# Transformer blocks: mixer, FFN, routed experts, then mLSTM-attention stage

A Trainium2 kernel in Tile, and a series of changes to it. Each change is traced through the code, then its result is given.

The kernel holds 256 tokens of width 1024 and runs two stages; in the first, a mixer is followed by a dense FFN or by eight experts ranked by load, with capacities from 256 down to 64. Weights stream by DMA into `wraw` slots. Most products split fp32 operands into `hi` and `lo` parts and sum three matmuls in PSUM; the small experts multiply fp32 directly. `gather` builds one-hot matrices on VectorE, collects an expert's tokens on TensorE and keeps `ohT` and `gs` to scatter and scale the result into `z`. PSUM is eight banks under tags "a", "b" and "c" with 4, 2 and 2 banks. The framework orders engines from tile accesses, and a slot passes on when all accesses to its tile are done.

## The kernel

This version passes the check below. Parts that the changes do not touch are left out, as marked.

~~~python
import math
from contextlib import ExitStack, contextmanager
import numpy as np
import concourse.bass as bass
import concourse.tile as tile
from concourse import mybir
from concourse.bass import ds
F32 = mybir.dt.float32
F32R = mybir.dt.float32r
BF = mybir.dt.bfloat16
I32 = mybir.dt.int32
AF = mybir.ActivationFunctionType
ALU = mybir.AluOpType
AX = mybir.AxisListType.X
PSUM = bass.MemoryType.PSUM
P = 128
T = 256
D = 1024
DEPTH = 2
ALPHA = (2.0 * DEPTH) ** 0.25
NEG = -1e30
CAPS = [256, 128, 128, 128, 128, 64, 64, 64]
FF = 2816
FE = 3584
NE = 8
# ... lines 26 to 100 left out
COL_AT = {}
def _columns(inp):
    parts, off = [], 0
    def add(name, v):
        nonlocal off
        parts.append(v)
        COL_AT[name] = off
        off += v.shape[1]
    def vec(name, v):
        add(name, np.ascontiguousarray(np.asarray(v).reshape(-1, P).T))
# ... lines 111 to 132 left out
class Kern:
    def __init__(self, ctx, tc, A, out, dump=None, upto=None):
        self.ctx, self.tc, self.nc, self.A, self.out = ctx, tc, tc.nc, A, out
        self.dump = dump or (lambda *a: None)
        self.upto = upto
        e = ctx.enter_context
        self.cst = e(tc.tile_pool(name="cst", bufs=1))
        self.sm = e(tc.tile_pool(name="sm", bufs=4))
        self.ps = e(tc.tile_pool(name="ps", bufs=1, space=PSUM))
    @contextmanager
    def phase(self, name, nraw, nhl, nx, nrow):
        self.nraw, self.nhl, self.nx, self.nrow = nraw, nhl, nx, nrow
        with self.tc.tile_pool(name="wp" + name, bufs=1) as self.wp, self.tc.tile_pool(name="big" + name, bufs=1) as self.big:
            yield
    def bank(self, tag, name):
        bufs = {"a": 4, "b": 2, "c": 2}[tag]
        return self.ps.tile([P, 512], F32, name=name, tag=tag, bufs=bufs)
    def small(self, shape, name, dt=F32):
        return self.sm.tile(shape, dt, name=name, tag=name)
    def C(self, name):
        which, o, n = CONST_AT[name]
        return (self.const2 if which else self.const)[:, o:o + n]
    def col(self, name, k, n=1):
        o = COL_AT[name] + k
        return self.cols[:, o:o + n]
    def wraw(self, src, k, n, rows=None):
        t = self.wp.tile([P, 2048], F32, name="wraw", tag="wraw", bufs=self.nraw)
        v = t[:, :k * n].rearrange("p (k n) -> p k n", n=n)
        self.nc.sync.dma_start(v, src)
        return v
    def wsplit(self, raw, k, n):
        nc = self.nc
        hi = self.wp.tile([P, 2048], F32R, name="whi", tag="whi", bufs=self.nhl)[:, :k * n].rearrange("p (k n) -> p k n", n=n)
        lo = self.wp.tile([P, 2048], F32R, name="wlo", tag="wlo", bufs=self.nhl)[:, :k * n].rearrange("p (k n) -> p k n", n=n)
        step = max(1, 1024 // n)
        for a in range(0, k, step):
            b = min(k, a + step)
            nc.scalar.activation(hi[:, a:b], raw[:, a:b], AF.Copy)
            nc.vector.tensor_sub(lo[:, a:b], raw[:, a:b], hi[:, a:b])
        return hi, lo
    def wload(self, w2d, k0, kn, c0, n):
        src = w2d[k0 * P:(k0 + kn) * P, c0:c0 + n].rearrange("(k p) n -> p k n", p=P)
        raw = self.wraw(src, kn, n)
        return self.wsplit(raw, kn, n)
    def mm3(self, ps, ahi, alo, bhi, blo, start, stop):
        mm = self.nc.tensor.matmul
        mm(ps, ahi, bhi, start=start, stop=False)
        mm(ps, ahi, blo, start=False, stop=False)
        mm(ps, alo, bhi, start=False, stop=stop)
    def split(self, hi, lo, src, hi_engine="act"):
        if hi_engine == "act":
            self.nc.scalar.activation(hi, src, AF.Copy)
        else:
            self.nc.vector.tensor_copy(hi, src)
        self.nc.vector.tensor_sub(lo, src, hi)
    def rsqrt(self, v, n, name, pool=None):
# ... lines 189 to 191 left out
        else:
            y, t = pool.tile([P, n], F32, name=name + "_y"), pool.tile([P, n], F32, name=name + "_t")
# ... lines 194 to 200 left out
    def row(self, v, n=1024):
        t = self.big.tile([P, n], F32, name="row", tag=f"row{n}", bufs=self.nrow if n == 1024 else 1)
        self.nc.gpsimd.dma_start(t, bass.AP(tensor=v.tensor, offset=v.offset, ap=[[0, P], [1, n]]))
        return t
    def setup(self):
        nc, A = self.nc, self.A
        self.x_in = self.xp.tile([P, 2, D], F32, name="xin", tag="z", bufs=2)
        for t in range(2):
            nc.sync.dma_start(self.x_in[:, t], A["x"][0, t * P:(t + 1) * P])
        self.const = self.cst.tile(list(CONST.shape), F32, name="const")
        _, o, n = CONST_AT["ident"]
        nc.scalar.dma_start(self.const[:, o:o + n], A["consts"][:, o:o + n])
        self.cols = self.cst.tile(list(A["cols"].shape), F32, name="cols")
        nc.scalar.dma_start(self.cols, A["cols"])
        nc.scalar.dma_start(self.const[:, n:], A["consts"][:, n:])
        self.wr = self.cst.tile([P, 8, 8], F32, name="wr")
        nc.scalar.dma_start(self.wr, A["w_router"][0].rearrange("(k p) e -> p k e", p=P))
        self.ident = self.C("ident")
        self.ones = self.cst.tile([P, P], F32, name="ones")
        nc.vector.memset(self.ones, 1.0)
        self.om = self.cst.tile([P, P], F32, name="om")
        nc.vector.memset(self.om, 1.0 / 512)
        self.identb = self.cst.tile([P, P], BF, name="identb")
        nc.vector.tensor_copy(self.identb, self.ident)
        self.mb = self.cst.tile([P, 2, P], BF, name="mb")
        nc.vector.tensor_copy(self.mb[:, 0], self.C("m_le"))
        nc.vector.tensor_copy(self.mb[:, 1], self.C("m_ge"))
    def ln_hat(self, z, xhat):
        nc = self.nc
        st = self.small([P, 2, 6], "ln_st")
        for s in range(2):
            nc.vector.bn_stats(st[:, s], z[:, s * 512:(s + 1) * 512])
        mv = self.small([P, 2], "ln_mv")
        nc.vector.bn_aggr(mv, st)
        v = self.small([P, 1], "ln_v")
        nc.vector.tensor_scalar(v, mv[:, 1:2], 1e-5, None, op0=ALU.add)
        r = self.rsqrt(v, 1, "ln")
        nc.vector.tensor_scalar(xhat, z, mv[:, 0:1], r, op0=ALU.subtract, op1=ALU.mult)
    def to_T(self, xhat, gcol, bcol, keep=False):
        nc = self.nc
        hi = self.big.tile([P, 8, T], F32R, name="xhi", tag="xhi", bufs=self.nx)
        lo = self.big.tile([P, 8, T], F32R, name="xlo", tag="xlo", bufs=self.nx)
        full = self.keep_pool.tile([P, 8, T], F32, name="xfull") if keep else None
        for j in range(4):
# ... lines 245 to 249 left out
            f = full[:, 2 * j:2 * j + 2] if keep else self.big.tile([P, 2, T], F32, name="xTf", tag="xTf")
# ... lines 251 to 257 left out
    def affine_rows(self, h, g, b):
        nc = self.nc
        gr, br = self.row(g), self.row(b)
        for t in range(2):
            nc.vector.tensor_mul(h[:, t], h[:, t], gr)
            nc.vector.tensor_add(h[:, t], h[:, t], br)
    def wstat(self, ps, hi, lo, xhi, xlo, kk, k, start, stop, cols):
        mm = self.nc.tensor.matmul
        mm(ps, hi[:, kk, cols], xhi[:, k], start=start, stop=False)
        mm(ps, hi[:, kk, cols], xlo[:, k], start=False, stop=False)
        mm(ps, lo[:, kk, cols], xhi[:, k], start=False, stop=stop)
    def gemm_T(self, w2d, c0, n, xhi, xlo, evict, tag="a"):
        for p0 in range(0, n, 256):
            pn = min(256, n - p0)
            hi, lo = self.wload(w2d, 0, 8, c0 + p0, pn)
            pt = self.bank(tag, "gT")
            for bb in range(pn // P):
                ps = pt[:, bb * 256:(bb + 1) * 256]
                for k in range(8):
                    self.wstat(ps, hi, lo, xhi, xlo, k, k, k == 0, k == 7, slice(bb * P, (bb + 1) * P))
                evict(p0 // P + bb, ps)
    def gemm_tok(self, w2d, c0, n, xhi, xlo, evict, tag="a", K=8):
        pts = [self.bank(tag, "gk") for _ in range(2)]
        per = 2048 // n
# ... lines 282 to 292 left out
    def ln_T(self, z, g, b, gname, bname, keep=False, T_=True):
        for t in range(2):
            self.ln_hat(z[:, t], z[:, t])
        r = (None, None, None)
        if T_:
            r = self.to_T(z, lambda k: self.col(gname, k), lambda k: self.col(bname, k), keep)
        self.affine_rows(z, g, b)
        return r
    def first(self):
# ... lines 302 to 305 left out
        for i in range(DEPTH):
            mhi, mlo = self.mixer(i, hi, lo)
            z = self.xp.tile([P, 2, D], F32, name="z1", tag="z", bufs=2)
# ... lines 309 to 311 left out
            for n in range(2):
                def ev(t, ps, n=n):
                    nc.vector.tensor_add(z[:, t, n * 512:(n + 1) * 512], ps, h[:, t, n * 512:(n + 1) * 512])
                self.gemm_tok(A["w_out"][i], n * 512, 512, mhi, mlo, ev)
            h = z
            with tc.tile_pool(name=f"route{i}", bufs=1) as self.keep_pool:
# ... lines 318 to 320 left out
            z = self.xp.tile([P, 2, D], F32, name="z2", tag="z", bufs=2)
# ... lines 322 to 332 left out
    def mixer(self, i, hi, lo):
        nc, A, tc = self.nc, self.A, self.tc
        w = A["w_in"][i]
        mhi = self.big.tile([P, 8, T], F32R, name="mhi", tag="xhi", bufs=2)
        mlo = self.big.tile([P, 8, T], F32R, name="mlo", tag="xlo", bufs=2)
        with tc.tile_pool(name=f"mix{i}", bufs=1) as mp:
            bias = mp.tile([P, 2, 8, 128], F32, name="bias")
# ... lines 340 to 343 left out
            sig = mp.tile([P, 4, T], F32, name="sig")
            u = mp.tile([P, 4, T + 30], F32, name="u", tag="u")
            nc.gpsimd.memset(u, 0.0)
            q = mp.tile([P, 4, T], F32, name="q")
            k = mp.tile([P, 4, T], F32, name="k")
            vb = mp.tile([P, 4, 512], F32, name="vb")
            vrow = mp.tile([P, 512], F32, name="vrow")
# ... lines 351 to 353 left out
            self.gemm_T(w, 512, 512, hi, lo, lambda b, ps: nc.scalar.activation(
                sig[:, b], ps, AF.Sigmoid, bias=bcol(4 + b)))
            self.gemm_T(w, 0, 512, hi, lo, lambda b, ps: nc.vector.scalar_tensor_tensor(
                u[:, b, 15:15 + T], ps, bcol(b), sig[:, b], op0=ALU.add, op1=ALU.mult))
            y = mp.tile([P, 4, T], F32, name="y")
            for b in range(4):
                cw = lambda j: self.col(f"conv_w{i}", b * 31 + j)
                nc.vector.tensor_scalar(y[:, b], u[:, b, 0:T], cw(0), self.col(f"conv_b{i}", b),
                                        op0=ALU.mult, op1=ALU.add)
                for j in range(1, 31):
                    nc.vector.scalar_tensor_tensor(y[:, b], u[:, b, j:j + T], cw(j), y[:, b],
                                                   op0=ALU.mult, op1=ALU.add)
            self.gemm_T(w, 1024, 512, hi, lo, lambda b, ps: nc.vector.tensor_scalar(
                q[:, b].rearrange("p (j r c) -> p r j c", j=4, r=4), ps.rearrange("p (r j c) -> p r j c", r=4, j=4),
                bcol(8 + b), 0.125, op0=ALU.add, op1=ALU.mult))
            self.gemm_T(w, 1536, 512, hi, lo, lambda b, ps: nc.scalar.activation(
                k[:, b], ps, AF.Identity, bias=bcol(12 + b)))
            v = mp.tile([P, 2, 512], F32, name="v", tag="sig")
            self.gemm_tok(w, 2048, 512, hi, lo, lambda t, ps: nc.vector.tensor_add(v[:, t], ps, vrow))
            for j in range(4):
                b0 = min(max(j * 16 - 8, 0), 32)
                for ii in range(4):
                    nc.scalar.dma_start(vb[ii * 32:(ii + 1) * 32, j],
                                        v[(ii % 2) * 64 + b0:(ii % 2) * 64 + b0 + 32, ii // 2])
            pm = self.bank("b", "pm")
            for b in range(4):
# ... lines 380 to 382 left out
            sq = mp.tile([P, 4, T], F32, name="sq", tag="u")
# ... lines 384 to 387 left out
            var = mp.tile([P, T], F32, name="var")
# ... lines 389 to 391 left out
            for b in range(4):
                nc.scalar.activation(sq[:, b], y[:, b], AF.Silu, bias=self.col(f"conv_ln_b{i}", b),
                                     scale=self.col(f"conv_ln_g{i}", b))
            self.split(mhi[:, :4], mlo[:, :4], sq)
            self.dump(f"convT{i}", sq)
            for jp in range(2):
                s = mp.tile([P, 8, 128], F32, name="s", bufs=2)
                sv = s.rearrange("p (h two) k -> p two h k", two=2)
                bv_ = bias[:, jp].rearrange("p (h two) k -> p two h k", two=2)
                for hh in range(2):
                    pt = self.bank("a", "sc")
                    for h4 in range(4):
                        h = h4 * 2 + hh
                        pr = slice(hh * 64, hh * 64 + 64)
                        for jj in range(2):
                            j = jp * 2 + jj
                            b0 = min(max(j * 16 - 8, 0), 32)
                            qv = q[pr, h // 2, j * 64:(j + 1) * 64]
                            kv = k[pr, h // 2].rearrange("p (r c) -> p r c", r=4)[:, :, b0:b0 + 32]
                            nc.tensor.matmul(pt[jj * 64:(jj + 1) * 64, h4 * P:(h4 + 1) * P], qv, kv,
                                             start=True, stop=True)
                    nc.vector.tensor_add(sv[:, hh], pt.rearrange("p (h k) -> p h k", h=4), bv_[:, hh])
                mx = self.small([P, 8], "amx")
                nc.vector.tensor_reduce(mx, s, axis=AX, op=ALU.max, negate=True)
                sums = self.small([P, 8], "asum")
                for h in range(8):
                    nc.scalar.activation(s[:, h], s[:, h], AF.Exp, bias=mx[:, h:h + 1], accum_out=sums[:, h:h + 1])
                nc.vector.reciprocal(sums, sums)
                nc.vector.tensor_mul(s, s, sums[:, :, None].to_broadcast([P, 8, 128]))
                pT = mp.tile([P, 8, P], F32, name="pT")
# ... lines 422 to 433 left out
                for b in range(4):
                    src = po[:, b * P:(b + 1) * P].rearrange("p (j r c) -> p r j c", j=2, r=4)
                    dst = lambda tl: tl[:, 4 + b].rearrange("p (r j c) -> p r j c", r=4, j=4)[:, :, jp * 2:jp * 2 + 2]
                    nc.scalar.activation(dst(mhi), src, AF.Copy)
                    nc.vector.tensor_sub(dst(mlo), src, dst(mhi))
# ... lines 439 to 441 left out
    def ple(self, i, hi, lo, h, z):
        nc, A, tc = self.nc, self.A, self.tc
        with tc.tile_pool(name=f"ple{i}", bufs=1) as pp:
            pt_in = pp.tile([P, 2, 256], F32, name="p_in")
# ... lines 446 to 450 left out
            phi = pp.tile([P, 2, T], F32R, name="phi")
            plo = pp.tile([P, 2, T], F32R, name="plo")
            self.split(phi.rearrange("p k t -> p (k t)"), plo.rearrange("p k t -> p (k t)"), pt)
            e = pp.tile([P, 2, D], F32, name="e")
            gb = self.row(A["ple_gate_b"][i])
            for n in range(2):
                sl = slice(n * 512, (n + 1) * 512)
                def ev(t, ps):
                    nc.vector.tensor_add(e[:, t, sl], ps, gb[:, sl])
                    nc.scalar.activation(e[:, t, sl], e[:, t, sl], AF.Sigmoid)
                self.gemm_tok(A["ple_gate_w"][i], n * 512, 512, hi, lo, ev)
                def ev2(t, ps):
                    nc.vector.tensor_mul(e[:, t, sl], ps, e[:, t, sl])
                    nc.vector.scalar_tensor_tensor(z[:, t, sl], h[:, t, sl], ALPHA, e[:, t, sl],
                                                   op0=ALU.mult, op1=ALU.add)
                self.gemm_tok(A["ple_w"][i], n * 512, 512, phi, plo, ev2, K=2)
    def ffn_pass(self, pool, w1, w3, w2, hi, lo, nff, evict):
        nc = self.nc
        acc = [[self.bank("a", "acc") for _ in range(2)] for _ in range(2)]
        nchunk = nff // 256
        prev = None
        def down(c, ghi, glo, b0):
            whi, wlo = self.wsplit(self.wraw(w2(c * 2, 2), 2, 1024), 2, 1024)
            for kk in range(2):
                f = c * 2 + kk
                for t in range(2):
                    for n in range(2):
                        self.mm3(acc[t][n], ghi[:, b0 + kk, t * P:(t + 1) * P], glo[:, b0 + kk, t * P:(t + 1) * P],
                                 whi[:, kk, n * 512:(n + 1) * 512], wlo[:, kk, n * 512:(n + 1) * 512],
                                 start=(f == 0), stop=(f == nff // P - 1))
        for c in range(nchunk):
            ws = [self.wsplit(self.wraw(w(c * 256, 256), 8, 256), 8, 256) for w in (w1, w3)]
            if c % 2 == 0:
                ghi = pool.tile([P, 4, T], F32R, name="ghi", bufs=2)
                glo = pool.tile([P, 4, T], F32R, name="glo", bufs=2)
            for bb in range(2):
                b = c % 2 * 2 + bb
                pt = self.bank("b", "hps")
                for m in range(2):
                    for k in range(8):
                        wh, wl = ws[m]
                        self.wstat(pt[:, m * 256:(m + 1) * 256], wh, wl, hi, lo, k, k, k == 0, k == 7,
                                   slice(bb * P, (bb + 1) * P))
                s = pool.tile([P, T], F32, name="silu", bufs=2)
                nc.scalar.activation(s, pt[:, :256], AF.Silu)
                g = pool.tile([P, T], F32, name="gg", bufs=2)
                nc.vector.tensor_mul(g, s, pt[:, 256:])
                self.split(ghi[:, b], glo[:, b], g)
            if prev is not None:
                down(*prev)
            prev = (c, ghi, glo, c % 2 * 2)
        down(*prev)
        for t in range(2):
            for n in range(2):
                evict(t, n, acc[t][n])
    def ffn(self, hi, lo, z):
        nc, A = self.nc, self.A
        with self.tc.tile_pool(name="ffn", bufs=1) as pool:
            def up(w):
                return lambda c0, n: w[0][:, c0:c0 + n].rearrange("(k p) n -> p k n", p=P)
            def w2(f, kn):
                return A["ffn_w2"][0][f * P:(f + kn) * P].rearrange("(k p) n -> p k n", p=P)
            def ev(t, n, ps):
                sl = slice(n * 512, (n + 1) * 512)
                nc.vector.tensor_add(z[:, t, sl], z[:, t, sl], ps)
            self.ffn_pass(pool, up(A["ffn_w1"]), up(A["ffn_w3"]), w2, hi, lo, FF, ev)
    def router(self, full):
        nc = self.nc
        rt = self.keep_pool
        lg = rt.tile([P, 2, 8], F32, name="lg")
# ... lines 521 to 525 left out
        V = nc.vector
        lt8 = self.C("lt8").rearrange("p (a b) -> p a b", a=8)
        eid = self.C("eid")
        c1 = rt.tile([P, 2, 8, 8], F32, name="c1")
        c2 = rt.tile([P, 2, 8, 8], F32, name="c2")
        rank = rt.tile([P, 2, 8], F32, name="rank")
# ... lines 532 to 538 left out
        sel = rt.tile([P, 2, 8], F32, name="sel")
# ... lines 540 to 548 left out
        place = rt.tile([P, 2, 8], F32, name="place")
        V.scalar_tensor_tensor(place, pt[:, :16].rearrange("p (t e) -> p t e", t=2), 1.0, sel, op0=ALU.add, op1=ALU.mult)
        cnt = rt.tile([P, 8], F32, name="cnt")
        V.tensor_copy(cnt, pt[:, 16:24])
        d1 = rt.tile([P, 8, 8], F32, name="d1")
        d2 = rt.tile([P, 8, 8], F32, name="d2")
# ... lines 555 to 559 left out
        at = rt.tile([P, 8], F32, name="at")
        V.tensor_reduce(at, d1, axis=AX, op=ALU.add)
        oh = rt.tile([P, 8, 8], F32, name="oh")
        V.tensor_tensor(oh, at[:, None, :].to_broadcast([P, 8, 8]), eid[:, :, None].to_broadcast([P, 8, 8]), op=ALU.is_equal)
        V.tensor_mul(d1, oh, eid[:, None, :].to_broadcast([P, 8, 8]))
        ordf = rt.tile([P, 8], F32, name="ordf")
        V.tensor_reduce(ordf, d1, axis=AX, op=ALU.add)
        ordi = rt.tile([P, 8], I32, name="ordi")
# ... lines 568 to 570 left out
        cs = rt.tile([P, 8], F32, name="cs")
        V.tensor_reduce(cs, d2, axis=AX, op=ALU.add)
        V.tensor_sub(cs, cs, self.C("caps"))
        ovf = rt.tile([P, 1], F32, name="ovf")
        V.tensor_reduce(ovf, cs, axis=AX, op=ALU.max)
        V.tensor_scalar(ovf, ovf, 0.0, None, op0=ALU.max)
        self.ovi = self.cst.tile([P, 1], I32, name="ovi")
        V.tensor_copy(self.ovi, ovf)
        v1 = rt.tile([P, 2], F32, name="v1")
        V.tensor_reduce(v1, lg, axis=AX, op=ALU.max)
        m1 = rt.tile([P, 2, 8], F32, name="m1")
        m2 = rt.tile([P, 2, 8], F32, name="m2")
        V.tensor_scalar(m1, rank, 0.0, None, op0=ALU.is_equal)
        V.tensor_scalar(m2, rank, 1.0, None, op0=ALU.is_equal)
        lm = rt.tile([P, 2, 8], F32, name="lm")
        V.tensor_mul(lm, lg, m2)
        v2 = rt.tile([P, 2], F32, name="v2")
# ... lines 588 to 596 left out
        self.place = self.cst.tile([P, 2, 8], F32, name="places")
        self.gate = self.cst.tile([P, 2, 8], F32, name="gates")
# ... lines 599 to 606 left out
    def moe(self, _, h, z):
        nc, A, tc = self.nc, self.A, self.tc
        self.h, self.z = h, z
        with tc.tile_pool(name="moe", bufs=1) as mp:
            self.mp = mp
            for p in range(8):
                self.expert(p, 0, CAPS[p])
            ov = nc.values_load(self.ovi[0:1, 0:1], min_val=0, max_val=256)
            with tc.If(ov > 0):
                for p in (1, 2, 5, 6):
                    self.expert(p, CAPS[p], 128)
    def w_up(self, name, p, c0, n, k0=0, kn=8):
        w = self.A[name][0]
        return w[ds(self.ex[p], 1), k0 * P:(k0 + kn) * P, c0:c0 + n].rearrange("o (k p) n -> p (o k) n", p=P)
    def w_down(self, p, f, kn):
        return self.A["moe_w2"][0][ds(self.ex[p], 1), f * P:(f + kn) * P].rearrange("o (k p) n -> p (o k) n", p=P)
    def gather(self, p, s0, cap):
        nc, mp = self.nc, self.mp
        wide = max(cap, P)
        oh = mp.tile([P, 2, 256], F32, name="oh", bufs=2)[:, :, :wide]
        iota = self.C("iota2") if cap == 64 else self.C("iota")[:, s0:s0 + cap]
        for t in range(2):
            nc.vector.tensor_scalar(oh[:, t], iota, self.place[:, t, p:p + 1], None, op0=ALU.is_equal)
        if cap == 64:
            xs = mp.tile([P, 8, 64], F32, name="xs", bufs=2)
        else:
            xh = self.big.tile([P, 8, T], F32R, name="xeh", tag="xhi", bufs=2)[:, :, :cap]
            xl = self.big.tile([P, 8, T], F32R, name="xel", tag="xlo", bufs=2)[:, :, :cap]
        per = 512 // cap
        for j in range(8 // per):
            pt = self.bank("c", "pg")
            for jj in range(per):
                k = j * per + jj
                for t in range(2):
                    nc.tensor.matmul(pt[:, jj * cap:(jj + 1) * cap], self.h[:, t, k * P:(k + 1) * P], oh[:, t, :cap],
                                     start=(t == 0), stop=(t == 1))
            v = pt.rearrange("p (k s) -> p k s", s=cap)
            sl = slice(j * per, (j + 1) * per)
            if cap == 64:
                nc.scalar.activation(xs[:, sl], v, AF.Copy)
            else:
                nc.scalar.activation(xh[:, sl], v, AF.Copy)
                nc.vector.tensor_sub(xl[:, sl], v, xh[:, sl])
        ohT = mp.tile([P, 2, T], F32, name="ohT", bufs=2)
        gs = mp.tile([P, 2], F32, name="gs", bufs=2)
        pt = self.bank("c", "pgT")
        for s in range(wide // P):
            for t in range(2):
                nc.tensor.transpose(pt[:, s * 256 + t * P:s * 256 + (t + 1) * P], oh[:, t, s * P:(s + 1) * P], self.ident)
        nc.scalar.activation(ohT[:, :wide // P], pt[:, :wide * 2].rearrange("p (s t) -> p s t", t=T), AF.Copy)
        pt = self.bank("c", "pgs")
        for s in range(wide // P):
            for t in range(2):
                nc.tensor.matmul(pt[:, s:s + 1], oh[:, t, s * P:(s + 1) * P], self.gate[:, t, p:p + 1], start=(t == 0), stop=(t == 1))
        nc.vector.tensor_copy(gs[:, :wide // P], pt[:, :wide // P])
        return ((xs,) if cap == 64 else (xh, xl)), ohT, gs
    def add_z(self, t, n, ps):
        sl = slice(n * 512, (n + 1) * 512)
        self.nc.vector.tensor_add(self.z[:, t, sl], self.z[:, t, sl], ps)
    def expert(self, p, s0, cap):
        nc, mp = self.nc, self.mp
        x, ohT, gs = self.gather(p, s0, cap)
        mm = nc.tensor.matmul
        if cap == 256:
            yg = [mp.tile([P, D], F32, name="yg", tag="ygs", bufs=2) for _ in range(2)]
            def ev(s, n, ps):
                nc.scalar.activation(yg[s][:, n * 512:(n + 1) * 512], ps, AF.Copy, scale=gs[:, s:s + 1])
            self.ffn_pass(mp, lambda c0, n: self.w_up("moe_w1", p, c0, n), lambda c0, n: self.w_up("moe_w3", p, c0, n),
                          lambda f, kn: self.w_down(p, f, kn), x[0], x[1], FE, ev)
            for t in range(2):
                for n in range(2):
                    pt = self.bank("c", "pz")
                    for s in range(2):
                        mm(pt, ohT[:, s, t * P:(t + 1) * P], yg[s][:, n * 512:(n + 1) * 512], start=(s == 0), stop=(s == 1))
                    self.add_z(t, n, pt)
            return
        small = cap == 64
        ys = [self.bank("b", "y") for _ in range(1 if small else 2)]
        prev = None
        nchunk = FE // 512
        def down(c, g):
            pt = self.bank("c", "ptg")
            if small:
                for b in range(4):
                    nc.tensor.transpose(pt[:, b * 64:(b + 1) * 64], g[64:, b * P:(b + 1) * P], self.ident[64:, 64:])
                gT = mp.tile([P, 4, 64], F32, name="gT", bufs=2)
                nc.scalar.activation(gT, pt[:, :256].rearrange("p (b s) -> p b s", b=4), AF.Copy)
            else:
                for b in range(4):
                    nc.tensor.transpose(pt[:, b * P:(b + 1) * P], g[:, b * P:(b + 1) * P], self.ident)
                ghi = mp.tile([P, 4, P], F32R, name="eghi", tag="ghi", bufs=2)
                glo = mp.tile([P, 4, P], F32R, name="eglo", tag="glo", bufs=2)
                self.split(ghi.rearrange("p a b -> p (a b)"), glo.rearrange("p a b -> p (a b)"), pt)
            for k0 in (0, 2):
                raw = self.wraw(self.w_down(p, c * 4 + k0, 2), 2, 1024)
                if not small:
                    whi, wlo = self.wsplit(raw, 2, 1024)
                for kk in range(2):
                    f = c * 4 + k0 + kk
                    st, sp = f == 0, f == FE // P - 1
                    for n in range(2):
                        cs = slice(n * 512, (n + 1) * 512)
                        if small:
                            mm(ys[0][n * 64:(n + 1) * 64], gT[:, k0 + kk], raw[:, kk, cs], start=st, stop=sp)
                        else:
                            self.mm3(ys[n], ghi[:, k0 + kk], glo[:, k0 + kk], whi[:, kk, cs], wlo[:, kk, cs], st, sp)
        for c in range(nchunk):
            g = mp.tile([P, 512], F32, name="eg", bufs=2)
            s = mp.tile([P, 512], F32, name="es", bufs=2)
            if small:
                pt = self.bank("a", "h13")
                for kh in range(2):
                    ws = [self.wraw(self.w_up(w, p, c * 512, 512, kh * 4, 4), 4, 512) for w in ("moe_w1", "moe_w3")]
                    for kk in range(4):
                        k = kh * 4 + kk
# ... lines 722 to 725 left out
            else:
                hs = []
                for w in ("moe_w1", "moe_w3"):
                    pt = self.bank("a", "h")
                    hs.append(pt)
                    for kh in range(2):
                        raw = self.wraw(self.w_up(w, p, c * 512, 512, kh * 4, 4), 4, 512)
                        whi, wlo = self.wsplit(raw, 4, 512)
                        for kk in range(4):
                            k = kh * 4 + kk
                            self.mm3(pt, x[0][:, k], x[1][:, k], whi[:, kk], wlo[:, kk], k == 0, k == 7)
                nc.scalar.activation(s, hs[0], AF.Silu)
                nc.vector.tensor_mul(g, s, hs[1])
            if prev is not None:
                down(*prev)
            prev = (c, g)
        down(*prev)
        yg = mp.tile([P, 2, 512], F32, name="ygs", tag="ygs", bufs=2)
        if small:
            nc.scalar.activation(yg[:, 0], ys[0], AF.Copy, scale=gs[:, 0:1])
        else:
            for n in range(2):
                nc.scalar.activation(yg[:, n], ys[n], AF.Copy, scale=gs[:, 0:1])
        for t in range(2):
            for n in range(2):
                pt = self.bank("c", "pz")
                if small:
                    mm(pt, ohT[n * 64:(n + 1) * 64, 0, t * P:(t + 1) * P], yg[n * 64:(n + 1) * 64, 0], start=True, stop=True)
                else:
                    mm(pt, ohT[:, 0, t * P:(t + 1) * P], yg[:, n], start=True, stop=True)
                self.add_z(t, n, pt)
    def second_setup(self):
        nc, A = self.nc, self.A
        self.const2 = self.c2.tile(list(CONST2.shape), F32, name="const2")
        nc.scalar.dma_start(self.const2, A["consts2"])
        self.mp_ = self.c2.tile([P, 2, P], BF, name="mpos")
        nc.vector.tensor_scalar(self.mp_, self.mb, -1.0, None, op0=ALU.mult)
        self.sinkr = self.c2.tile([P, 2, 8], F32, name="sinkr")
        v = A["sink_2"]
        nc.scalar.dma_start(self.sinkr, bass.AP(tensor=v.tensor, offset=v.offset, ap=[[0, P], [8, 2], [1, 8]]))
    def ada(self, l):
        nc, A = self.nc, self.A
        if l == 0:
            self.scp = self.c2.tile([P, 8, 32], F32, name="scp")
# ... lines 770 to 773 left out
        mods = self.c2.tile([P, 2, 24], F32, name=f"mods{l}")
        for ch in range(6):
# ... lines 776 to 782 left out
            row = self.big.tile([P, 512], F32, name="adarow", tag="adarow")
# ... lines 784 to 793 left out
    def rms_hat(self, x, out):
        nc = self.nc
        ss = self.small([P, 2], "rss")
        for t in range(2):
            nc.scalar.activation(out[:, t], x[:, t], AF.Square, accum_out=ss[:, t:t + 1])
        nc.vector.tensor_scalar(ss, ss, 1.0 / D, 1e-6, op0=ALU.mult, op1=ALU.add)
        r = self.rsqrt(ss, 2, "rms")
        for t in range(2):
            nc.vector.tensor_scalar(out[:, t], x[:, t], r[:, t:t + 1], None, op0=ALU.mult)
    def att_weights(self, l, c0, half):
        nc = self.nc
        w = self.A["w_in_2"][l]
        src = w[:, c0:c0 + 512].rearrange("(k p) (v h n) -> p k v h n", p=P, v=2, h=2)[:, :, :, half]
        t = self.wp.tile([P, 2048], F32, name="wraw", tag="wraw", bufs=self.nraw)
        for v in range(2):
            nc.sync.dma_start(t.rearrange("p (k v n) -> p k v n", k=8, v=2)[:, :, v], src[:, :, v])
        raw = t.rearrange("p (k v g d) -> p v k g d", k=8, v=2, g=2)
        hi = self.wp.tile([P, 2048], F32R, name="whi", tag="whi", bufs=self.nhl)
        lo = self.wp.tile([P, 2048], F32R, name="wlo", tag="wlo", bufs=self.nhl)
# ... lines 813 to 816 left out
        return hi.rearrange("p (k n) -> p k n", k=8), lo.rearrange("p (k n) -> p k n", k=8)
    def gemm_att(self, l, c0, xhi, xlo, evict):
        for half in range(2):
            hi, lo = self.att_weights(l, c0, half)
            pt = self.bank("a", "gA")
            for g2 in range(2):
                ps = pt[:, g2 * 256:(g2 + 1) * 256]
                for k in range(8):
                    self.wstat(ps, hi, lo, xhi, xlo, k, k, k == 0, k == 7, slice(g2 * P, (g2 + 1) * P))
                evict(half * 2 + g2, ps)
    def hybrid(self, l, s, xt, pool, full):
# ... lines 828 to 830 left out
        xh = self.big.tile([P, 2 * D], F32, name="xh2", tag="z", bufs=2).rearrange("p (t d) -> p t d", t=2)
        self.rms_hat(xt, xh)
        hi, lo, _ = self.to_T(xh, lambda k: mods[:, s, 8 + k:9 + k], lambda k: mods[:, s, k:k + 1])
        nm = "xc"[s]
        wgr = pool.tile([P, 8, 16], F32, name="wgr")
        nc.gpsimd.dma_start(wgr, w[:, 3840:3856].rearrange("(k p) n -> p k n", p=P))
        wg = [self.wp.tile([P, 2048], F32R, name=n, tag=n, bufs=self.nhl)[:, :1024].rearrange("p (k n) -> p k n", k=8)
# ... lines 838 to 849 left out
        ir = pool.tile([36, T], F32, name="ir")
        fr = pool.tile([36, T], F32, name="fr")
# ... lines 852 to 854 left out
        qk = pool.tile([P, 8, T], F32, name="qk")
        def ev_qk(b, ps):
            up = pool.tile([P, T + 4], F32, name="up", bufs=2)
            nc.gpsimd.memset(up[:, 0:2], 0.0)
            nc.gpsimd.memset(up[:, T + 2:], 0.0)
            S.activation(up[:, 2:2 + T], ps, AF.Copy)
            cw = lambda j: self.col(f"conv_w_2{l}", b * 5 + j)
            V.tensor_scalar(qk[:, b], up[:, 0:T], cw(0), None, op0=ALU.mult)
            for j in range(1, 5):
                V.scalar_tensor_tensor(qk[:, b], up[:, j:j + T], cw(j), qk[:, b], op0=ALU.mult, op1=ALU.add)
            S.activation(qk[:, b], qk[:, b], AF.Silu, bias=self.col(f"conv_b_2{l}", b))
        self.gemm_T(w, 1280, 1024, hi, lo, ev_qk)
        ve = pool.tile([P, 2, 4, 129], F32, name="ve")
# ... lines 868 to 870 left out
        kT = self.keys[l, s] = self.c2.tile([P, T], F32, name=f"kT{l}{s}") if s else pool.tile([P, T], F32, name="kT")
        vt = self.vals[l, s] = self.c2.tile([P, 2, P], F32, name=f"vt{l}{s}") if s else pool.tile([P, 2, P], F32, name="vt")
        vT = pool.tile([P, T], F32, name="vT")
        def rope(dst, src, cos, sin):
            pr = self.bank("c", "prope")
            nc.tensor.matmul(pr[:, :T], self.C("perm"), src, start=True, stop=True)
            t2 = pool.tile([P, T], F32, name="rt2")
            V.tensor_mul(t2, pr[:, :T], self.C(sin))
            V.tensor_mul(dst, src, self.C(cos))
            V.tensor_add(dst, dst, t2)
        def ev_kv(b, ps):
# ... lines 882 to 889 left out
            else:
                kr = pool.tile([P, T], F32, name="qraw", bufs=2)
# ... lines 892 to 894 left out
        if full:
            qT = pool.tile([P, 4, T], F32, name="qT")
            def ev_q(g, ps):
                if s:
                    V.tensor_scalar(qT[:, g], ps, 0.125, None, op0=ALU.mult)
                else:
                    qr = pool.tile([P, T], F32, name="qraw", bufs=2)
                    S.activation(qr, ps, AF.Copy)
                    rope(qT[:, g], qr, "cosq", "sinq")
            self.gemm_att(l, 0, hi, lo, ev_q)
            az = pool.tile([P, 4, T], F32, name="az")
            self.gemm_att(l, 768, hi, lo, lambda g, ps: S.activation(az[:, g], ps, AF.Silu))
            so = pool.tile([P, 2, 512], F32, name="so")
            self.gemm_tok(w, 2816, 512, hi, lo, lambda t, ps: S.activation(so[:, t], ps, AF.Sigmoid))
            sz = pool.tile([P, 2, 512], F32, name="sz")
            hgr = self.row(A["head_g_2"][l], 512)
            def ev_z(t, ps):
                S.activation(sz[:, t], ps, AF.Silu)
                V.tensor_mul(sz[:, t], sz[:, t], hgr)
# ... lines 914 to 917 left out
        mhi = self.big.tile([P, 8, T], F32R, name="mhi2", tag="xhi", bufs=self.nx)
        mlo = self.big.tile([P, 8, T], F32R, name="mlo2", tag="xlo", bufs=self.nx)
# ... lines 920 to 926 left out
        gr = self.big.tile([P, D], F32, name="gater", tag="row1024", bufs=self.nrow)
        for hh in range(2):
            pgb = self.bank("c", "pgb")
            for kk in range(4):
                k = hh * 4 + kk
                dg = self.sm.tile([P, P], F32, name="dg", bufs=2)
# ... lines 933 to 936 left out
        for n in range(2):
            pts = [self.bank("a", "po2") for _ in range(2)]
            for part in (1, 0):
                t_ = self.wp.tile([P, 2048], F32, name="wraw", tag="wraw", bufs=self.nraw)
# ... lines 941 to 955 left out
            for t in range(2):
                sl = slice(n * 512, (n + 1) * 512)
                tmp = pool.tile([P, 512], F32, name="otmp", tag="p512", bufs=3)
# ... lines 959 to 961 left out
    def gate_rows(self, pool, ir, fr, l, s):
        nc, V, S = self.nc, self.nc.vector, self.nc.scalar
        rw = lambda n: pool.tile([36, T], F32, name="r_" + n)
# ... lines 965 to 968 left out
        mc = pool.tile([36, 3], F32, name="r_mc")
        dl = pool.tile([36, 2], F32, name="r_dl")
# ... lines 971 to 978 left out
        def vw(t, d, c):
            r = slice(32 * d, 32 * d + 4)
            v = t[r, c * P:(c + 1) * P]
            return v[:, ::-1] if d else v
# ... lines 983 to 998 left out
        if s == 1:
            mf = self.mfin[l] = self.c2.tile([36, 1], F32, name=f"mfin{l}")
# ... lines 1001 to 1011 left out
        cols = pool.tile([P, 8, 36], F32, name="gcols")
        V.tensor_copy(cols, pc[:, :288].rearrange("p (q n) -> p q n", q=8))
        kd = 0 if s == 0 else 1
        dg = pool.tile([36, 36], F32, name="dg36")
# ... lines 1016 to 1018 left out
        dec = pool.tile([P, 36], F32, name="dec")
        V.tensor_copy(dec, pd[:, :36])
        return M, cols, dec
    def mlstm(self, pool, qk, ve, st, l, s, full):
# ... lines 1023 to 1027 left out
        if s:
            Ct = self.Ct[l] = self.c2.tile([P, 8, 129], F32, name=f"Ct{l}")
# ... lines 1030 to 1032 left out
        hs = pool.tile([P, 2, 4, P], F32, name="hs") if full else None
        ST, kt = {}, {}
        for c in range(2):
# ... lines 1036 to 1043 left out
            kt[c] = pool.tile([P, 4, P], F32, name="kt", bufs=2)
            S.activation(kt[c], pk.rearrange("p (h d) -> p h d", h=4), AF.Copy, scale=ks)
        for k in range(2):
            for d in range(2):
# ... lines 1048 to 1050 left out
                if full:
# ... lines 1052 to 1055 left out
                    AT = pool.tile([P, 512], F32, name="AT", tag="p512", bufs=3).rearrange("p (h t) -> p h t", h=4)
# ... lines 1057 to 1059 left out
                    for hp in range(2):
# ... lines 1061 to 1064 left out
                        if inter:
# ... lines 1066 to 1069 left out
                            ie = pool.tile([P, 2, 129], F32, name="ie", bufs=2)
# ... lines 1071 to 1088 left out
                for hp in range(2):
                    pc = self.bank("c", "pC")
                    for j in range(2):
                        h = hp * 2 + j
                        kw = pool.tile([P, P], F32, name="kw", bufs=2)
# ... lines 1094 to 1103 left out
    def mpost(self, pool, hs, so, sz, mhi, mlo):
        nc, V, S = self.nc, self.nc.vector, self.nc.scalar
        hm = hs.rearrange("p c h d -> p c (h d)")
        jk = pool.tile([P, P], F32, name="jk")
        ss = pool.tile([P, 8], F32, name="mss")
# ... lines 1109 to 1123 left out
    def attend(self, pool, l, qT, srcs, window, az, mhi, mlo):
# ... lines 1125 to 1127 left out
        W = nk * 256
        for n in range(2):
            qs = slice(n * P, (n + 1) * P)
            po = self.bank("b", "po3")
            for gh in range(2):
                pT = self.big.tile([P, 2 * D], F32, name="pT2", tag="z", bufs=2)[:, :4 * W].rearrange(
                    "p (k v g q) -> p k v g q", k=2 * nk, v=2, g=2)
                for g2 in range(2):
                    for kv in range(2):
# ... lines 1137 to 1149 left out
                        p = pool.tile([P, 512], F32, name="prob", tag="p512", bufs=3)[:, :W]
# ... lines 1151 to 1168 left out
            at = pool.tile([P, 512], F32, name="att", tag="p512", bufs=3).rearrange("p (g q) -> p g q", g=4)
            V.tensor_mul(at, po.rearrange("p (g q) -> p g q", g=4), az[:, :, qs])
            self.split(mhi[:, :4, qs], mlo[:, :4, qs], at)
    def second(self, x):
# ... lines 1173 to 1178 left out
        ctx = self.xp.tile([P, 2, D], F32, name="ctxt", tag="z", bufs=2)
        for t in range(2):
            nc.scalar.dma_start(ctx[:, t], A["ctx_2"][0, t * P:(t + 1) * P])
        for l in range(2):
            with tc.tile_pool(name=f"ctx{l}", bufs=1) as pool:
# ... lines 1184 to 1186 left out
        for l in range(2):
            with tc.tile_pool(name=f"lat{l}", bufs=1) as pool:
                self.hybrid(l, 0, x, pool, True)
            self.dump(f"x{l}", x)
        xo = self.big.tile([P, 2 * D], F32, name="xo", tag="z", bufs=2).rearrange("p (t d) -> p t d", t=2)
# ... lines 1192 to 1196 left out
def build(ctx, tc, A, out, dump=None, upto=None):
    K = Kern(ctx, tc, A, out, dump, upto)
    K.xp = ctx.enter_context(tc.tile_pool(name="xp", bufs=1))
    K.setup()
    with K.phase("1", 4, 3, 2, 2):
        h = K.first()
    if upto:
        return K
    with tc.tile_pool(name="c2", bufs=1) as K.c2, K.phase("2", 3, 2, 1, 1):
        K.second(h)
    return K
def build_second(ctx, tc, A, out, dump=None, upto=None):
    K = Kern(ctx, tc, A, out, dump, upto)
    K.xp = ctx.enter_context(tc.tile_pool(name="xp", bufs=1))
    K.setup()
    x = K.xp.tile([P, 2, D], F32, name="xs", tag="z", bufs=2)
    for t in range(2):
        tc.nc.scalar.dma_start(x[:, t], A["xin"][t * P:(t + 1) * P])
    with tc.tile_pool(name="c2", bufs=1) as K.c2, K.phase("2", 3, 2, 1, 1):
        K.second(x)
    return K
_DIRECT = ["x", "p", "ln_in_g", "ln_in_b", "w_in", "b_in", "w_out", "b_out", "ln1_g", "ln1_b", "ffn_w1", "ffn_w3", "ffn_w2",
           "w_router", "moe_w1", "moe_w3", "moe_w2", "ple_w", "ple_gate_w", "ple_gate_b", "ln2_g", "ln2_b", "ctx_2",
           "w_ada_2", "w_in_2", "sink_2", "head_g_2", "w_out_2", "final_g_2"]
def _layout(inputs):
    arrays = {n: np.ascontiguousarray(inputs[n]) for n in _DIRECT}
    dr, dc = _rpb_index()
    g = np.asarray(inputs["rpb"])[:, :, dr, dc]
    arrays["rpbg"] = np.ascontiguousarray(g.transpose(0, 2, 3, 1, 4, 5).reshape(DEPTH, P, 2, 8, P))
    arrays["cols"] = _columns(inputs)
    arrays["consts"] = CONST
    arrays["consts2"] = CONST2
    return arrays
def kernel(**inputs):
# ... lines 1231 to 1234 left out
    for name, a in _layout(inputs).items():
        arrays[f"in_{name}"] = a
        A[name] = nc.dram_tensor(f"in_{name}", a.shape, mybir.dt.from_np(a.dtype), kind="ExternalInput").ap()
    out = nc.dram_tensor("out_0", (1, T, D), F32, kind="ExternalOutput").ap()
# ... lines 1239 to 1243 left out
~~~

## The check

Each version is built for the chip and then run in the instruction-level simulator with its race detector on. The run must end, and the outputs must be finite and agree with the reference within bounds. A version can fail by a data race (a PSUM bank conflict among them), a semaphore race, a deadlock, NaN or inf, wrong values, a read of memory that it has not written, or a refusal by the build. The simulator fills memory that was never written with NaN and refuses most reads of bytes that still belong to an earlier tile. Tile gives a tile its slot at its first write; tiles of one tag take their slots in the order in which the code first writes them, while other ready work may be reordered; a deadlock over slots is found when the kernel is built.

## Change 1, to the kernel above

~~~diff
--- before.py
+++ after.py
@@ -469,22 +469,20 @@
         acc = [[self.bank("a", "acc") for _ in range(2)] for _ in range(2)]
         nchunk = nff // 256
         prev = None
-        def down(c, ghi, glo, b0):
+        def down(c, ghi, glo):
             whi, wlo = self.wsplit(self.wraw(w2(c * 2, 2), 2, 1024), 2, 1024)
             for kk in range(2):
                 f = c * 2 + kk
                 for t in range(2):
                     for n in range(2):
-                        self.mm3(acc[t][n], ghi[:, b0 + kk, t * P:(t + 1) * P], glo[:, b0 + kk, t * P:(t + 1) * P],
+                        self.mm3(acc[t][n], ghi[:, kk, t * P:(t + 1) * P], glo[:, kk, t * P:(t + 1) * P],
                                  whi[:, kk, n * 512:(n + 1) * 512], wlo[:, kk, n * 512:(n + 1) * 512],
                                  start=(f == 0), stop=(f == nff // P - 1))
         for c in range(nchunk):
             ws = [self.wsplit(self.wraw(w(c * 256, 256), 8, 256), 8, 256) for w in (w1, w3)]
-            if c % 2 == 0:
-                ghi = pool.tile([P, 4, T], F32R, name="ghi", bufs=2)
-                glo = pool.tile([P, 4, T], F32R, name="glo", bufs=2)
+            ghi = pool.tile([P, 2, T], F32R, name="ghi", bufs=2)
+            glo = pool.tile([P, 2, T], F32R, name="glo", bufs=2)
             for bb in range(2):
-                b = c % 2 * 2 + bb
                 pt = self.bank("b", "hps")
                 for m in range(2):
                     for k in range(8):
@@ -495,10 +493,11 @@
                 nc.scalar.activation(s, pt[:, :256], AF.Silu)
                 g = pool.tile([P, T], F32, name="gg", bufs=2)
                 nc.vector.tensor_mul(g, s, pt[:, 256:])
-                self.split(ghi[:, b], glo[:, b], g)
+                self.split(ghi[:, bb], glo[:, bb], g)
             if prev is not None:
                 down(*prev)
-            prev = (c, ghi, glo, c % 2 * 2)
+            prev = (c, ghi, glo)
+            yield
         down(*prev)
         for t in range(2):
             for n in range(2):
@@ -513,7 +512,8 @@
             def ev(t, n, ps):
                 sl = slice(n * 512, (n + 1) * 512)
                 nc.vector.tensor_add(z[:, t, sl], z[:, t, sl], ps)
-            self.ffn_pass(pool, up(A["ffn_w1"]), up(A["ffn_w3"]), w2, hi, lo, FF, ev)
+            for _ in self.ffn_pass(pool, up(A["ffn_w1"]), up(A["ffn_w3"]), w2, hi, lo, FF, ev):
+                pass
     def router(self, full):
         nc = self.nc
         rt = self.keep_pool
@@ -609,12 +609,40 @@
         self.h, self.z = h, z
         with tc.tile_pool(name="moe", bufs=1) as mp:
             self.mp = mp
-            for p in range(8):
-                self.expert(p, 0, CAPS[p])
+            self.moe_main()
             ov = nc.values_load(self.ovi[0:1, 0:1], min_val=0, max_val=256)
             with tc.If(ov > 0):
                 for p in (1, 2, 5, 6):
-                    self.expert(p, CAPS[p], 128)
+                    for _ in self.expert(p, CAPS[p], 128, self.gather(p, CAPS[p], 128)):
+                        pass
+    def moe_main(self):
+        big = self.expert(0, 0, CAPS[0], self.gather(0, 0, CAPS[0]))
+        small = [p for p in range(8) if CAPS[p] == 64]
+        mid = [p for p in range(8) if CAPS[p] == 128]
+        ready = {p: self.gather(p, 0, 64) for p in small[:2]}
+        n = 0
+        def smalls():
+            for i, p in enumerate(small):
+                for c, _ in enumerate(self.expert(p, 0, 64, ready.pop(p))):
+                    if c == 3 and i + 2 < len(small):
+                        ready[small[i + 2]] = self.gather(small[i + 2], 0, 64)
+                    yield
+        side = smalls()
+        steps_b, steps_s = FE // 256 + 1, (FE // 512 + 1) * len(small)
+        done = 0
+        for i in range(steps_b):
+            next(big, None)
+            while done < (i + 1) * steps_s // steps_b:
+                next(side, None)
+                done += 1
+        for g in (big, side):
+            for _ in g:
+                pass
+        ready = {mid[0]: self.gather(mid[0], 0, 128)}
+        for i, p in enumerate(mid):
+            for c, _ in enumerate(self.expert(p, 0, 128, ready.pop(p))):
+                if c == 4 and i + 1 < len(mid):
+                    ready[mid[i + 1]] = self.gather(mid[i + 1], 0, 128)
     def w_up(self, name, p, c0, n, k0=0, kn=8):
         w = self.A[name][0]
         return w[ds(self.ex[p], 1), k0 * P:(k0 + kn) * P, c0:c0 + n].rearrange("o (k p) n -> p (o k) n", p=P)
@@ -647,8 +675,8 @@
             else:
                 nc.scalar.activation(xh[:, sl], v, AF.Copy)
                 nc.vector.tensor_sub(xl[:, sl], v, xh[:, sl])
-        ohT = mp.tile([P, 2, T], F32, name="ohT", bufs=2)
-        gs = mp.tile([P, 2], F32, name="gs", bufs=2)
+        ohT = mp.tile([P, 2, T], F32, name="ohT", bufs=3)
+        gs = mp.tile([P, 2], F32, name="gs", bufs=4)
         pt = self.bank("c", "pgT")
         for s in range(wide // P):
             for t in range(2):
@@ -663,16 +691,16 @@
     def add_z(self, t, n, ps):
         sl = slice(n * 512, (n + 1) * 512)
         self.nc.vector.tensor_add(self.z[:, t, sl], self.z[:, t, sl], ps)
-    def expert(self, p, s0, cap):
+    def expert(self, p, s0, cap, ready):
         nc, mp = self.nc, self.mp
-        x, ohT, gs = self.gather(p, s0, cap)
+        x, ohT, gs = ready
         mm = nc.tensor.matmul
         if cap == 256:
             yg = [mp.tile([P, D], F32, name="yg", tag="ygs", bufs=2) for _ in range(2)]
             def ev(s, n, ps):
                 nc.scalar.activation(yg[s][:, n * 512:(n + 1) * 512], ps, AF.Copy, scale=gs[:, s:s + 1])
-            self.ffn_pass(mp, lambda c0, n: self.w_up("moe_w1", p, c0, n), lambda c0, n: self.w_up("moe_w3", p, c0, n),
-                          lambda f, kn: self.w_down(p, f, kn), x[0], x[1], FE, ev)
+            yield from self.ffn_pass(mp, lambda c0, n: self.w_up("moe_w1", p, c0, n), lambda c0, n: self.w_up("moe_w3", p, c0, n),
+                                     lambda f, kn: self.w_down(p, f, kn), x[0], x[1], FE, ev)
             for t in range(2):
                 for n in range(2):
                     pt = self.bank("c", "pz")
@@ -714,7 +742,7 @@
             g = mp.tile([P, 512], F32, name="eg", bufs=2)
             s = mp.tile([P, 512], F32, name="es", bufs=2)
             if small:
-                pt = self.bank("a", "h13")
+                pt = self.bank("c", "h13")
                 for kh in range(2):
                     ws = [self.wraw(self.w_up(w, p, c * 512, 512, kh * 4, 4), 4, 512) for w in ("moe_w1", "moe_w3")]
                     for kk in range(4):
@@ -739,6 +767,7 @@
             if prev is not None:
                 down(*prev)
             prev = (c, g)
+            yield
         down(*prev)
         yg = mp.tile([P, 2, 512], F32, name="ygs", tag="ygs", bufs=2)
         if small:
~~~

The change makes `ffn_pass` and `expert` generators, interleaves expert 0 with the small experts in `moe_main`, and gathers two small experts ahead. Two things are to be checked: whether the `gather` of `small[i + 2]` at `c == 3` can get its `xs` and `ohT` slots without holding "c" banks that `h13` needs, and whether the `ygs` slots suffice for both streams.

Before the loop `moe_main` gathers experts 0, 5 and 6. The two `xs` slots go to 5 and 6, the three `ohT` slots to 0, 5 and 6. At `c == 3` of expert 5, `gather` runs for expert 7, and its `pg` and `pgT` take both "c" banks. The copy that empties `pg` needs a third `xs`, but expert 5 needs its own for chunks 4 to 6 and expert 6 has not begun. The copy that empties `pgT` needs a fourth `ohT`, and the three are read in the `pz` matmuls that end experts 0, 5 and 6.

`pgs` is next in tag "c"; chunk 4's `h13` and every `pz` stand behind it. So `xs` and `ohT` wait for expert 5 to advance, expert 5 waits for a "c" bank, and the banks wait for `xs` and `ohT`. The circle is closed.

The two `ygs` slots are given at first write. Each small expert writes one tile, the last at step 22 of `side`; expert 0 writes its pair afterwards, at step 15 of `big`. Those suffice, but the build deadlocks in `gather`.

Verdict: it deadlocks.

Result: the version deadlocked.

~~~text
DeadlockException: Deadlock detected!
Tile ctxt_16670 (needed by I-16671, InstDMACopy from kernel.py::1210) is waiting for a slot of tag 'z' of pool 'xp' (bufs=2); all of that tag's slots are held by z1_4256, z2_4661.
Tile oh_8998 (needed by I-8999, InstTensorScalarPtr from kernel.py::657) is waiting for a slot of tag 'oh' (without tag= or offset=, a tile's tag is its name) of pool 'moe' (bufs=2); all of that tag's slots are held by oh_5610, oh_8333.
Tile xs_5613 (needed by I-5631, InstActivation from kernel.py::674) is waiting for a slot of tag 'xs' (without tag= or offset=, a tile's tag is its name) of pool 'moe' (bufs=2); all of that tag's slots are held by xs_4921, xs_4953.
[cut]
~~~

## Change 2, to the kernel above

~~~diff
--- before.py
+++ after.py
@@ -469,22 +469,20 @@
         acc = [[self.bank("a", "acc") for _ in range(2)] for _ in range(2)]
         nchunk = nff // 256
         prev = None
-        def down(c, ghi, glo, b0):
+        def down(c, ghi, glo):
             whi, wlo = self.wsplit(self.wraw(w2(c * 2, 2), 2, 1024), 2, 1024)
             for kk in range(2):
                 f = c * 2 + kk
                 for t in range(2):
                     for n in range(2):
-                        self.mm3(acc[t][n], ghi[:, b0 + kk, t * P:(t + 1) * P], glo[:, b0 + kk, t * P:(t + 1) * P],
+                        self.mm3(acc[t][n], ghi[:, kk, t * P:(t + 1) * P], glo[:, kk, t * P:(t + 1) * P],
                                  whi[:, kk, n * 512:(n + 1) * 512], wlo[:, kk, n * 512:(n + 1) * 512],
                                  start=(f == 0), stop=(f == nff // P - 1))
         for c in range(nchunk):
             ws = [self.wsplit(self.wraw(w(c * 256, 256), 8, 256), 8, 256) for w in (w1, w3)]
-            if c % 2 == 0:
-                ghi = pool.tile([P, 4, T], F32R, name="ghi", bufs=2)
-                glo = pool.tile([P, 4, T], F32R, name="glo", bufs=2)
+            ghi = pool.tile([P, 2, T], F32R, name="ghi", bufs=2)
+            glo = pool.tile([P, 2, T], F32R, name="glo", bufs=2)
             for bb in range(2):
-                b = c % 2 * 2 + bb
                 pt = self.bank("b", "hps")
                 for m in range(2):
                     for k in range(8):
@@ -495,10 +493,11 @@
                 nc.scalar.activation(s, pt[:, :256], AF.Silu)
                 g = pool.tile([P, T], F32, name="gg", bufs=2)
                 nc.vector.tensor_mul(g, s, pt[:, 256:])
-                self.split(ghi[:, b], glo[:, b], g)
+                self.split(ghi[:, bb], glo[:, bb], g)
             if prev is not None:
                 down(*prev)
-            prev = (c, ghi, glo, c % 2 * 2)
+            prev = (c, ghi, glo)
+            yield
         down(*prev)
         for t in range(2):
             for n in range(2):
@@ -513,7 +512,8 @@
             def ev(t, n, ps):
                 sl = slice(n * 512, (n + 1) * 512)
                 nc.vector.tensor_add(z[:, t, sl], z[:, t, sl], ps)
-            self.ffn_pass(pool, up(A["ffn_w1"]), up(A["ffn_w3"]), w2, hi, lo, FF, ev)
+            for _ in self.ffn_pass(pool, up(A["ffn_w1"]), up(A["ffn_w3"]), w2, hi, lo, FF, ev):
+                pass
     def router(self, full):
         nc = self.nc
         rt = self.keep_pool
@@ -609,12 +609,40 @@
         self.h, self.z = h, z
         with tc.tile_pool(name="moe", bufs=1) as mp:
             self.mp = mp
-            for p in range(8):
-                self.expert(p, 0, CAPS[p])
+            self.moe_main()
             ov = nc.values_load(self.ovi[0:1, 0:1], min_val=0, max_val=256)
             with tc.If(ov > 0):
                 for p in (1, 2, 5, 6):
-                    self.expert(p, CAPS[p], 128)
+                    for _ in self.expert(p, CAPS[p], 128, self.gather(p, CAPS[p], 128)):
+                        pass
+    def moe_main(self):
+        big = self.expert(0, 0, CAPS[0], self.gather(0, 0, CAPS[0]))
+        small = [p for p in range(8) if CAPS[p] == 64]
+        mid = [p for p in range(8) if CAPS[p] == 128]
+        ready = {p: self.gather(p, 0, 64) for p in small[:2]}
+        n = 0
+        def smalls():
+            for i, p in enumerate(small):
+                for c, _ in enumerate(self.expert(p, 0, 64, ready.pop(p))):
+                    if c == 4 and i + 1 < len(small):
+                        ready[small[i + 1]] = self.gather(small[i + 1], 0, 64)
+                    yield
+        side = smalls()
+        steps_b, steps_s = FE // 256 + 1, (FE // 512 + 1) * len(small)
+        done = 0
+        for i in range(steps_b):
+            next(big, None)
+            while done < (i + 1) * steps_s // steps_b:
+                next(side, None)
+                done += 1
+        for g in (big, side):
+            for _ in g:
+                pass
+        ready = {mid[0]: self.gather(mid[0], 0, 128)}
+        for i, p in enumerate(mid):
+            for c, _ in enumerate(self.expert(p, 0, 128, ready.pop(p))):
+                if c == 4 and i + 1 < len(mid):
+                    ready[mid[i + 1]] = self.gather(mid[i + 1], 0, 128)
     def w_up(self, name, p, c0, n, k0=0, kn=8):
         w = self.A[name][0]
         return w[ds(self.ex[p], 1), k0 * P:(k0 + kn) * P, c0:c0 + n].rearrange("o (k p) n -> p (o k) n", p=P)
@@ -647,8 +675,8 @@
             else:
                 nc.scalar.activation(xh[:, sl], v, AF.Copy)
                 nc.vector.tensor_sub(xl[:, sl], v, xh[:, sl])
-        ohT = mp.tile([P, 2, T], F32, name="ohT", bufs=2)
-        gs = mp.tile([P, 2], F32, name="gs", bufs=2)
+        ohT = mp.tile([P, 2, T], F32, name="ohT", bufs=3)
+        gs = mp.tile([P, 2], F32, name="gs", bufs=4)
         pt = self.bank("c", "pgT")
         for s in range(wide // P):
             for t in range(2):
@@ -663,16 +691,16 @@
     def add_z(self, t, n, ps):
         sl = slice(n * 512, (n + 1) * 512)
         self.nc.vector.tensor_add(self.z[:, t, sl], self.z[:, t, sl], ps)
-    def expert(self, p, s0, cap):
+    def expert(self, p, s0, cap, ready):
         nc, mp = self.nc, self.mp
-        x, ohT, gs = self.gather(p, s0, cap)
+        x, ohT, gs = ready
         mm = nc.tensor.matmul
         if cap == 256:
             yg = [mp.tile([P, D], F32, name="yg", tag="ygs", bufs=2) for _ in range(2)]
             def ev(s, n, ps):
                 nc.scalar.activation(yg[s][:, n * 512:(n + 1) * 512], ps, AF.Copy, scale=gs[:, s:s + 1])
-            self.ffn_pass(mp, lambda c0, n: self.w_up("moe_w1", p, c0, n), lambda c0, n: self.w_up("moe_w3", p, c0, n),
-                          lambda f, kn: self.w_down(p, f, kn), x[0], x[1], FE, ev)
+            yield from self.ffn_pass(mp, lambda c0, n: self.w_up("moe_w1", p, c0, n), lambda c0, n: self.w_up("moe_w3", p, c0, n),
+                                     lambda f, kn: self.w_down(p, f, kn), x[0], x[1], FE, ev)
             for t in range(2):
                 for n in range(2):
                     pt = self.bank("c", "pz")
@@ -714,7 +742,7 @@
             g = mp.tile([P, 512], F32, name="eg", bufs=2)
             s = mp.tile([P, 512], F32, name="es", bufs=2)
             if small:
-                pt = self.bank("a", "h13")
+                pt = self.bank("c", "h13")
                 for kh in range(2):
                     ws = [self.wraw(self.w_up(w, p, c * 512, 512, kh * 4, 4), 4, 512) for w in ("moe_w1", "moe_w3")]
                     for kk in range(4):
@@ -739,6 +767,7 @@
             if prev is not None:
                 down(*prev)
             prev = (c, g)
+            yield
         down(*prev)
         yg = mp.tile([P, 2, 512], F32, name="ygs", tag="ygs", bufs=2)
         if small:
~~~

The change makes `ffn_pass` and `expert` generators, interleaves expert 0 with the small experts in `moe_main`, and gathers the next small expert at `c == 4`. Two things are to be checked: whether the "b" and "c" banks serve both streams without a cycle of waits, and whether each `gather`, including the repeated one for `small[1]`, finds free `xs`, `ohT` and `gs` slots.

During the interleaving expert 0 holds four "a" banks as `acc` and uses "b" for `hps`; a small expert keeps one "b" bank as `ys[0]` until its `yg` copy. Each `hps` is emptied by the `silu` and `gg` instructions of its own block, so the second "b" bank always comes back. In "c", `pg`, `pgT` and `pgs` are emptied inside `gather`, `ptg` inside `down`, and the `pt` of `h13` is rebound each chunk, so its reads end within its own. Expert 0's `pz` tiles follow at step 15 of `big`, after the small experts end at step 22 of `side`. Every bank wait points to earlier code.

The first gathers fill two `xs`, three `ohT` and three of four `gs` slots. At `c == 4` of expert 5, `ready[6]` is replaced, so the first set for 6 has no reader and is released after its writes. Tiles with later reads are one `xs` of two, and two `ohT` of three and two `gs` of four, for experts 0 and 5. For expert 7 the counts are equal, with 6 in place of 5. The middle experts come after both streams, with one gather ahead of the running expert, and `xhi` and `xlo` have two slots. The copies in `gather` always find slots.

Verdict: it passes the check.

Result: the version passed the check.

## Change 3, on top of change 2

~~~diff
--- before.py
+++ after.py
@@ -619,7 +619,7 @@
         big = self.expert(0, 0, CAPS[0], self.gather(0, 0, CAPS[0]))
         small = [p for p in range(8) if CAPS[p] == 64]
         mid = [p for p in range(8) if CAPS[p] == 128]
-        ready = {p: self.gather(p, 0, 64) for p in small[:2]}
+        ready = {p: self.gather(p, 0, 64) for p in small[:1]}
         n = 0
         def smalls():
             for i, p in enumerate(small):
@@ -696,8 +696,10 @@
         x, ohT, gs = ready
         mm = nc.tensor.matmul
         if cap == 256:
-            yg = [mp.tile([P, D], F32, name="yg", tag="ygs", bufs=2) for _ in range(2)]
+            yg = []
             def ev(s, n, ps):
+                if n == 0:
+                    yg.append(mp.tile([P, D], F32, name="yg", tag="ygs", bufs=3))
                 nc.scalar.activation(yg[s][:, n * 512:(n + 1) * 512], ps, AF.Copy, scale=gs[:, s:s + 1])
             yield from self.ffn_pass(mp, lambda c0, n: self.w_up("moe_w1", p, c0, n), lambda c0, n: self.w_up("moe_w3", p, c0, n),
                                      lambda f, kn: self.w_down(p, f, kn), x[0], x[1], FE, ev)
@@ -769,7 +771,7 @@
             prev = (c, g)
             yield
         down(*prev)
-        yg = mp.tile([P, 2, 512], F32, name="ygs", tag="ygs", bufs=2)
+        yg = mp.tile([P, 2, 512], F32, name="ygs", tag="ygs", bufs=3)
         if small:
             nc.scalar.activation(yg[:, 0], ys[0], AF.Copy, scale=gs[:, 0:1])
         else:
~~~

The change gathers only one small expert before the interleaved loop, creates expert 0's `yg` tiles inside `ev`, and gives `ygs` three buffers. Two things are to be checked: whether `yg[s]` exists and is the right tile at every call of `ev`, and whether `ready` holds an entry for each small expert when `smalls` pops it.

`ffn_pass` ends with `evict(t, n, acc[t][n])`, `t` outer and `n` inner: (0,0), (0,1), (1,0), (1,1). `ev` appends when `n == 0`, so the first call creates `yg[0]` and the third `yg[1]`, each before the activation in that call indexes `yg[s]`. The calls fill both 512-column halves, and the `pz` matmuls after `yield from` read complete tiles. Experts 5, 6 and 7 write their single `ygs` tiles by step 22 of `side`, before expert 0's pair at step 15 of `big`; three slots cover the pair and one tile still being read.

`ready` starts with expert 5, which the first pop removes. `FE // 512` is 7, so each small expert yields at `c` from 0 to 6. Expert 5 stores the entry for 6 at `c == 4`, expert 6 that for 7, and expert 7 stores nothing. Each entry exists before its pop. At these gathers one `xs` of two, two `ohT` of three and two `gs` of four have reads to come, so `pg`, `pgT` and `pgs` are emptied without waiting for later code.

Verdict: it passes the check.

Result: the version passed the check.

## Change 4, on top of change 3

~~~diff
--- before.py
+++ after.py
@@ -480,9 +480,11 @@
                                  start=(f == 0), stop=(f == nff // P - 1))
         for c in range(nchunk):
             ws = [self.wsplit(self.wraw(w(c * 256, 256), 8, 256), 8, 256) for w in (w1, w3)]
-            ghi = pool.tile([P, 2, T], F32R, name="ghi", bufs=2)
-            glo = pool.tile([P, 2, T], F32R, name="glo", bufs=2)
+            if c % 2 == 0:
+                ghi = pool.tile([P, 4, T], F32R, name="ghi", bufs=2)
+                glo = pool.tile([P, 4, T], F32R, name="glo", bufs=2)
             for bb in range(2):
+                b = c % 2 * 2 + bb
                 pt = self.bank("b", "hps")
                 for m in range(2):
                     for k in range(8):
~~~

The change makes `ghi` and `glo` four blocks wide again in `ffn_pass`, allocates them on even chunks only, and computes `b`. Two things are to be checked: whether the larger `ghi` and `glo` fit beside the other tiles of their pools, and whether each chunk's blocks written by `split` stay intact until the delayed `down` has read them.

A four-block `ghi` or `glo` takes 4 KiB per partition instead of 2, so four buffers add 8 KiB. The printed tiles of pool "moe" then come to 56 KiB, and with 80 for the weights, 42 for `big` and 16 for `xp` to 194. The Trainium skill's page on SBUF leaves about 208 KiB usable, so 14 remain for constants and small tiles. Size changes no block's contents.

`b` is computed as `c % 2 * 2 + bb`, but no line uses it: `self.split(ghi[:, bb], glo[:, bb], g)` still writes blocks 0 and 1, and `down` still reads `ghi[:, kk, ...]`. Chunks 0 and 1 now share one tile. Chunk 0 fills its blocks, chunk 1 overwrites them, and only then does `down(*prev)` for chunk 0 read.

The accesses are ordered as traced, so this is no race: chunk 0's `w2` rows meet chunk 1's activations. With 11 chunks in the FFN this spoils chunks 0, 2, 4, 6 and 8; with 14 in expert 0, all seven even ones. The sums are wrong.

Verdict: it gives wrong values.

Result: the version gave wrong values.

~~~text
output 0 (1, 256, 1024): relative error 1.014e+00 (under 2e-2 is asked for); farthest at (0, 215, 421): 72.24767303466797 for -168.97998046875
~~~

## Change 5, on top of change 3

~~~diff
--- before.py
+++ after.py
@@ -675,8 +675,8 @@
             else:
                 nc.scalar.activation(xh[:, sl], v, AF.Copy)
                 nc.vector.tensor_sub(xl[:, sl], v, xh[:, sl])
-        ohT = mp.tile([P, 2, T], F32, name="ohT", bufs=3)
-        gs = mp.tile([P, 2], F32, name="gs", bufs=4)
+        ohT = mp.tile([P, 2, T], F32, name="ohT", bufs=2)
+        gs = mp.tile([P, 2], F32, name="gs", bufs=2)
         pt = self.bank("c", "pgT")
         for s in range(wide // P):
             for t in range(2):
~~~

The change reduces the buffers of `ohT` from three to two and of `gs` from four to two in `gather`. Two things are to be checked: whether two `ohT` slots cover expert 0, the running small expert and the one gathered at `c == 4`, and whether the `pgT` and `pgs` banks can be released while later `h13` tiles need tag "c".

Expert 0's `ohT` is read by its `pz` matmuls, after all 14 chunks of `ffn_pass`; expert 5's by the `pz` matmuls at its own end. Their `gs` tiles are read in `ev` and in the `yg` copy. Both slots of each tag are therefore taken when `c == 4` of expert 5 gathers expert 6, which asks for a third of each.

In that `gather`, `pg` is emptied, since `xs` has a second slot. `pgT` then waits for the `ohT` copy and `pgs` for the `gs` copy, and together they hold both "c" banks. Expert 5's chunk 5 needs a "c" bank for `h13` and gets none. Its four `wraw` tiles fill the four slots set by `K.phase("1", 4, 3, 2, 2)`, so expert 0, with four chunks traced, gets no weights for its fifth.

`h13` waits for "c"; "c" waits for `ohT` and `gs`; these wait for expert 5 or expert 0 to finish; expert 5 waits for `h13`, and expert 0 for the `wraw` slots behind `h13`. The build deadlocks.

Verdict: it deadlocks.

Result: the version deadlocked.

~~~text
DeadlockException: Deadlock detected!
Tile ctxt_16670 (needed by I-16671, InstDMACopy from kernel.py::1212) is waiting for a slot of tag 'z' of pool 'xp' (bufs=2); all of that tag's slots are held by z1_4256, z2_4661.
Tile ohT_5806 (needed by I-5811, InstActivation from kernel.py::684) is waiting for a slot of tag 'ohT' (without tag= or offset=, a tile's tag is its name) of pool 'moe' (bufs=2); all of that tag's slots are held by ohT_4904, ohT_4940.
Tile gs_5807 (needed by I-5815, InstTensorCopy from kernel.py::689) is waiting for a slot of tag 'gs' (without tag= or offset=, a tile's tag is its name) of pool 'moe' (bufs=2); all of that tag's slots are held by gs_4905, gs_4941.
[cut]
~~~

## Change 6, on top of change 3

~~~diff
--- before.py
+++ after.py
@@ -619,7 +619,7 @@
         big = self.expert(0, 0, CAPS[0], self.gather(0, 0, CAPS[0]))
         small = [p for p in range(8) if CAPS[p] == 64]
         mid = [p for p in range(8) if CAPS[p] == 128]
-        ready = {p: self.gather(p, 0, 64) for p in small[:1]}
+        ready = {p: self.gather(p, 0, 64) for p in small[:2]}
         n = 0
         def smalls():
             for i, p in enumerate(small):
~~~

The change gathers two small experts instead of one before the interleaved loop in `moe_main`, leaving the `gather` at `c == 4` as it is. Two things are to be checked: whether the tiles of the first `gather` of `small[1]` are released in time for the second, and whether `ready.pop(p)` hands each small expert tiles that hold its own tokens.

The two gathers before the loop fill both `xs` slots with experts 5 and 6, and `ohT` and `gs` with 0, 5 and 6, three of three and three of four. At `c == 4` of expert 5, `ready[small[1]]` is assigned again, and no line has read the first tuple for 6. The only accesses to its `xs`, `ohT` and `gs` are the writes in its own `gather`, so they are released once written. Reads are still to come for one `xs`, two `ohT` and two `gs`. The second `gather` therefore finds a slot of each, its three copies empty `pg`, `pgT` and `pgs`, and chunk 5's `h13` gets a "c" bank.

`ready.pop(5)` returns the first gather of 5. `ready.pop(6)` returns the second gather of 6, made with the same arguments `(6, 0, 64)` from `self.h`, `self.place` and `self.gate`, which no printed line of `expert` or `gather` writes; `add_z` writes only `self.z`. `ready.pop(7)` returns what expert 6 gathered at `c == 4`. Each expert gets its own tokens, and the extra gather costs only work.

Verdict: it passes the check.

Result: the version passed the check.
